# A change to a kernel

A Trainium2 kernel in Tile for eight cores. Each change is traced through the code before it is run; then its result is given, and at the end why.

## The inputs

From the reference program:

~~~python
D_MODEL = 1024
BATCH = 1
SEQ = 1024
DEPTH = 2
ROPE_THETA = 10000.0
QBLOCK = 128
NORM_EPS = 1e-6
NEG_INF = -1e30
MLA_HEADS = 8
MLA_Q_LORA = 384
MLA_KV_LORA = 256
MLA_NOPE = 64
MLA_ROPE = 32
MLA_V = 64
SWA_HEADS = 8
SWA_KV_HEADS = 2
SWA_HD = 64
SWA_WINDOW = 128
DIFF_HEADS = 4
DIFF_HD = 64
FOX_HEADS = 8
FOX_HD = 64
FORGET_BIAS_MEAN = 3.0
EVEN_WIDTH = MLA_HEADS * MLA_V + SWA_HEADS * SWA_HD
ODD_WIDTH = DIFF_HEADS * 2 * DIFF_HD + FOX_HEADS * FOX_HD
EVEN_SPLITS = [MLA_Q_LORA, MLA_KV_LORA, MLA_ROPE, SWA_HEADS * SWA_HD,
               SWA_KV_HEADS * SWA_HD, SWA_KV_HEADS * SWA_HD, EVEN_WIDTH]
ODD_SPLITS = [DIFF_HEADS * 2 * DIFF_HD, DIFF_HEADS * 2 * DIFF_HD, DIFF_HEADS * 2 * DIFF_HD,
              FOX_HEADS * FOX_HD, FOX_HEADS * FOX_HD, FOX_HEADS * FOX_HD, FOX_HEADS, ODD_WIDTH]
EVEN_IN = sum(EVEN_SPLITS)
ODD_IN = sum(ODD_SPLITS)
kernel_name = 'hybrid_mla_swa_diff_fox_block'
_drawn_inputs = setup_float32
def setup_float32(seed: int = 0) -> dict:
    key = jax.random.key(0)
    ks = jax.random.split(key, 20)
    n_even = (DEPTH + 1) // 2
    n_odd = DEPTH // 2
    def nrm(k, shape, std):
        return std * jax.random.normal(k, shape, jnp.float32)
    return {
        'x': nrm(ks[0], (BATCH, SEQ, D_MODEL), 1.0),
        'c': nrm(ks[1], (BATCH, D_MODEL), 1.0),
        'w_ada': nrm(ks[2], (DEPTH, D_MODEL, 3 * D_MODEL), 0.5 * D_MODEL ** -0.5),
        'b_ada': nrm(ks[3], (DEPTH, 3 * D_MODEL), 0.01),
        'g_pre': 1.0 + nrm(ks[4], (DEPTH, D_MODEL), 0.02),
        'g_post': 1.0 + nrm(ks[5], (DEPTH, D_MODEL), 0.02),
        'ev_w_in': nrm(ks[6], (n_even, D_MODEL, EVEN_IN), D_MODEL ** -0.5),
        'ev_q_norm': 1.0 + nrm(ks[7], (n_even, MLA_Q_LORA), 0.02),
        'ev_kv_norm': 1.0 + nrm(ks[8], (n_even, MLA_KV_LORA), 0.02),
        'ev_w_uq': nrm(ks[9], (n_even, MLA_Q_LORA, MLA_HEADS * (MLA_NOPE + MLA_ROPE)), MLA_Q_LORA ** -0.5),
        'ev_w_ukv': nrm(ks[10], (n_even, MLA_KV_LORA, MLA_HEADS * (MLA_NOPE + MLA_V)), MLA_KV_LORA ** -0.5),
        'ev_sinks': nrm(ks[11], (n_even, SWA_HEADS), 0.5),
        'ev_w_out': nrm(ks[12], (n_even, EVEN_WIDTH, D_MODEL), EVEN_WIDTH ** -0.5),
        'od_w_in': nrm(ks[13], (n_odd, D_MODEL, ODD_IN), D_MODEL ** -0.5),
        'od_forget_bias': FORGET_BIAS_MEAN + nrm(ks[14], (n_odd, FOX_HEADS), 0.5),
        'od_lambda': nrm(ks[15], (n_odd, 4, DIFF_HD), 0.1),
        'od_subln': 1.0 + nrm(ks[16], (n_odd, 2 * DIFF_HD), 0.02),
        'od_w_out': nrm(ks[17], (n_odd, ODD_WIDTH, D_MODEL), ODD_WIDTH ** -0.5),
    }
def setup_float32(seed=0):
    import zlib
    import numpy as np
    out = dict(_drawn_inputs(seed))
    spreads = {}
    factors = {'b_ada': 3.006,
     'g_pre': 5.278,
     'g_post': 6.526,
     'ev_q_norm': 8.0,
     'ev_kv_norm': 8.0,
     'ev_sinks': 8.0,
     'od_subln': 8.0}
    for name, (base, spread) in spreads.items():
        noise = np.random.default_rng([zlib.crc32(name.encode()), seed]).standard_normal(out[name].shape)
        drawn = base * np.exp(spread * noise) if base else spread * noise
        out[name] = __import__('jax').numpy.asarray(drawn.astype(out[name].dtype))
    for name, factor in factors.items():
        out[name] = (out[name] * factor).astype(out[name].dtype)
    return out
def setup_inputs():
    return {k: jnp.asarray(v).astype(jnp.bfloat16) for k, v in setup_float32(0).items()}
~~~

## The kernel

This version passes the check below. Parts that the changes do not touch are left out, as marked.

~~~python
import math
import numpy as np
import ml_dtypes
from concourse import mybir
import concourse.bass as bass
from concourse.replica_groups import get_cc_xor_peer_info
BF = mybir.dt.bfloat16
F16 = mybir.dt.float16
F32 = mybir.dt.float32
AX = mybir.AxisListType
ALU = mybir.AluOpType
ACTF = mybir.ActivationFunctionType
GROUPS = [list(range(8))]
SEQ = 1024
NEG = -1e30
EPS = 1e-6
LAM_INIT = 0.8 - 0.6 * math.exp(-0.3 * 1)
CAUSAL = [[7], [0, 1], [6], [2], [5], [3], [4]]
WINDOW = [[0, 1], [2, 3], [4, 5], [6, 7]]
def input_shard_spec():
    ax = ("core_a", "core_b", "hbm")
    return {
        "w_ada": (None, None, ax),
        "b_ada": (None, ax),
    }
def _rope(dim):
# ... lines 27 to 40 left out
    ident = np.eye(128, dtype=np.float16)
    upper = np.triu(np.ones((128, 128), np.float32))
    return trig, cb, ident, upper
def kernel(tc, ins, outs):
    nc = tc.nc
    V, A, G, T, S = nc.vector, nc.scalar, nc.gpsimd, nc.tensor, nc.sync
# ... lines 47 to 53 left out
    with tc.sbuf_pool(name="per", bufs=1) as per, tc.sbuf_pool(name="wk", bufs=2) as wk, \
# ... lines 55 to 58 left out
        def P(shape, dt, name, tag=None):
            return per.tile(shape, dt, name=name, tag=tag or name)
        def W(shape, dt, tag, bufs=None):
            return wk.tile(shape, dt, tag=tag, name=tag, **({} if bufs is None else {"bufs": bufs}))
        def pS(shape, dt=F32):
            return psS.tile(shape, dt, tag="s", name="s")
        def pT(shape, dt=F32):
            return psT.tile(shape, dt, tag="st", name="st")
        def pO(shape, dt=F32):
            return psO.tile(shape, dt, tag="op", name="op")
        def pF(shape, dt=F32):
            return psF.tile(shape, dt, tag="fl", name="fl")
        mod0 = P([128, 8, 3], F32, "mod0")
        mod1 = P([128, 8, 3], F32, "mod1")
        rM = P([128, 8, 322], F16, "rM")
        rS = P([128, 8, 322], F16, "rS")
        rD = P([128, 8, 386], F16, "rD")
        rF = P([128, 8, 324], F16, "rF")
        oM = P([128, 8, 64], F16, "oM")
        oS = P([128, 8, 64], F16, "oS")
        oD = P([128, 8, 128], F16, "oD")
        oF = P([128, 8, 64], F16, "oF")
        xall = P([128, 8, 1024], BF, "xall")
        cw = P([8, 128], BF, "cw")
        S.dma_start(out=cw[:], in_=ins["c"].rearrange("b (k p) -> (b k) p", p=128))
        id8 = P([8, 8], BF, "id8")
        S.dma_start(out=id8[:], in_=id8_d[:])
        wada0 = P([128, 8, 384], BF, "wada0", "wada")
        S.dma_start(out=wada0[:], in_=ins["w_ada"][0].rearrange("(k p) n -> p k n", p=128))
        bv = P([6, 128], BF, "bv")
        S.dma_start(out=bv[:], in_=ins["b_ada"].rearrange("l (k p) -> (l k) p", p=128))
        cb = P([128, 640], BF, "cb")
        S.dma_start(out=cb[:], in_=cb_d[:])
        identB = cb[:, 0:128]
        xo = P([128, 1024], BF, "xo")
        S.dma_start(out=xo[:], in_=ins["x"][0][bass.ds(pid * 128, 128), :])
        ident = P([128, 128], F16, "ident")
        S.dma_start(out=ident[:], in_=ident_d[:])
        gv = P([32, 128], BF, "gv")
        S.dma_start(out=gv[0:16, :], in_=ins["g_pre"].rearrange("l (k p) -> (l k) p", p=128))
        S.dma_start(out=gv[16:32, :], in_=ins["g_post"].rearrange("l (k p) -> (l k) p", p=128))
        trig = P([128, 384], F32, "trig")
        S.dma_start(out=trig[:], in_=trig_d[bass.ds(pid * 128, 128), :])
        latn = P([128, 640], BF, "latn")
        S.dma_start(out=latn[:, 0:384], in_=ins["ev_q_norm"][0:1, :].broadcast_to([128, 384]))
        S.dma_start(out=latn[:, 384:640], in_=ins["ev_kv_norm"][0:1, :].broadcast_to([128, 256]))
# ... lines 105 to 109 left out
        w0g = P([128, 8, 1024], BF, "w0g", "T3")
        wo0 = P([128, 8, 1024], BF, "wo0", "T4")
        wo0d = ins["ev_w_out"][0].rearrange("(k p) n -> p k n", p=128)
        w1d = ins["od_w_in"][0].rearrange("(k p) n -> p k n", p=128)
        w1qk = P([128, 8, 1024], BF, "w1qk")
        wff = P([128, 8, 8], BF, "wff")
        w1f = xall
        nsk = P([128, 1], F32, "nsk")
        sinkb = P([128, 1], BF, "sinkb")
        sinkf = P([128, 1], F32, "sinkf")
# ... lines 120 to 134 left out
        def rsqrt(ss, n, tag):
            width = ss[0].shape[1]
            r = W([128, width], F32, tag)
            t = W([128, width], F32, tag + "t")
            if len(ss) == 2:
                V.scalar_tensor_tensor(t[:], ss[0], n * EPS, ss[1], op0=ALU.add, op1=ALU.add)
            else:
                V.tensor_scalar(t[:], ss[0], n * EPS, None, op0=ALU.add)
            G.tensor_tensor(r[:], t[:], mhalf[:, 0:width], op=ALU.pow)
            return r
# ... lines 145 to 149 left out
        with cc_cm as cc:
            sems = list(cc.sems)
            def after(load, trigger):
                tc.add_manual_dep(load.ins, trigger.ins.name,
                                  mybir.DependencyInfo(mybir.DependencyClass.Sync, mybir.DependencyReason.DATA),
                                  reason="exchange before bulk load")
            def warm_pe(n, pool=None):
                ps = (pool or pF)([128, 512])
                for _ in range(n):
                    T.matmul(ps[:], wz[:, 0:128], wz[:], start=True, stop=True)
            def a2a(dst, src, parts=None):
                sem = sems.pop(0)
                inc = 0
                for p, a, b in parts or [(128, 0, dst.shape[2])]:
                    inc += cc.remote_dma_broadcast_einops(dst[0:p, :, a:b], src[0:p, :, a:b], remote_sem=sem,
                                                          rearrange="R p S f -> S p R f")
                cc.wait_inc(sem, inc, acquire=[dst[:]])
            def allgather(dst, src):
                sem = sems.pop(0)
                inc = cc.remote_dma_broadcast_einops(dst[:], src[:], remote_sem=sem, repeat="R p f -> S p R f")
                cc.wait_inc(sem, inc, acquire=[dst[:]])
            warm_pe(3)
            cps = pO([128, 8], BF)
# ... lines 173 to 184 left out
            def ada_mm(wa, ps):
                for c in range(3):
                    for k in range(8):
                        T.matmul(ps[:, c, :], wa[:, k, c * 128:(c + 1) * 128], cond[:, k, :],
                                 start=(k == 0), stop=(k == 7))
            def ada_send(l, dst, ps):
                m = P([128, 3], F32, f"modme{l}")
                tmp = W([128, 3], F32, "adat")
                V.tensor_tensor(tmp[:], ps[:, :, 0], bcol[:, 3 * l:3 + 3 * l], op=ALU.add)
                last = V.tensor_tensor(m[:], ps[:, :, 1], tmp[:], op=ALU.add)
                allgather(dst, m)
                return last
# ... lines 197 to 218 left out
            A.activation(jk[:, 0:512], xo[:, 0:512], ACTF.Square, accum_out=ssx[:, 0:1])
            V.scalar_tensor_tensor(jk[:, 512:1024], xo[:, 512:1024], 1.0, xo[:, 512:1024], op0=ALU.mult, op1=ALU.mult, accum_out=ssx[:, 1:2])
            r0 = rsqrt([ssx[:, 0:1], ssx[:, 1:2]], 1024, "r0")
            id32 = W([128, 128], F32, "gt")
            V.tensor_scalar(id32[:], ident[:], 32.0, None, op0=ALU.mult)
            gps = pO([128, 32], BF)
            T.transpose(gps[:], gv[:], identB[0:32, 0:32])
            V.tensor_copy(gcol[:], gps[:])
# ... lines 227 to 251 left out
            KO = [0, 4, 1, 5, 2, 6, 3, 7]
            gpr = {}
            def gate_cols(l, modf):
                gc = W([128, 8], F32, "gc")
                G.tensor_tensor(gc[:], modf[:, 16:24], gcol[:, 16 + 8 * l:24 + 8 * l], op=ALU.mult)
                gb = W([128, 8, 128], F16, "gb", bufs=1)
                G.tensor_scalar(gb[:], gc[:].unsqueeze(2).broadcast_to([128, 8, 128]), 32.0, None, op0=ALU.mult)
                gpr[l] = (gb, P([128, 1024], F16, f"gp{l}", "GP"), [])
            def gate_mm(l, b):
                ps = pF([128, 512])
                for k in range(4):
                    T.matmul(ps[:, k * 128:(k + 1) * 128], gpr[l][0][:, 4 * b + k, :], ident[:], start=True, stop=True)
                gpr[l][2].append(ps)
            def gate_ev(l, b):
                A.activation(gpr[l][1][:, b * 512:(b + 1) * 512], gpr[l][2][b][:], ACTF.Identity)
            def proj(ps, lhs, w, a, b, order=None):
                n = w.shape[1]
                order = order or list(range(n))
                for k in order:
                    T.matmul(ps, lhs[:, k, :], w[:, k, a:b], start=(k == order[0]), stop=(k == order[-1]))
# ... lines 272 to 334 left out
            def kT_mm(g):
                for h in range(4):
                    for k in range(2):
                        T.matmul(kTp[g][:, h, :], wkv4[:, k, 4 * g + h, 0:64], latT[:, 3 + k, :], start=(k == 0), stop=(k == 1))
# ... lines 339 to 375 left out
            def pairs_T(zr, H):
                tp = pT([128, H // 2, 128], F16)
                for b in range(H // 2):
                    T.transpose(tp[:, b, :], zr[:, 2 * b:2 * b + 2, :].rearrange("p h d -> p (h d)"), ident[:])
                return tp
            def swa_q():
                tp = pairs_T(zrq, 8)
                sS2 = sS[0:64].rearrange("p (b e) f -> p b e f", e=2)
                A.activation(sS2[:, :, 0, 0:128], tp[0:64], ACTF.Identity)
                A.activation(sS2[:, :, 1, 0:128], tp[64:128], ACTF.Identity)
                rot_k()
            def swa_k():
                tp = pairs_T(zrk, 2)
                for g in range(2):
                    s_ready = A.activation(sS[0:64, 4 * g:4 * g + 4, 128:256], tp[g * 64:(g + 1) * 64].broadcast_to([64, 4, 128]), ACTF.Identity)
                a2a(rS, sS, [(64, 0, 256), (128, 256, 322)])
                after(S.dma_start(out=wada1[:], in_=ins["w_ada"][1].rearrange("(k p) n -> p k n", p=128)), s_ready)
                S.dma_start(out=wo0[:, 0:4, :], in_=wo0d[:, 0:4, :])
                S.dma_start(out=wo0[:, 4:8, :], in_=wo0d[:, 4:8, :])
                gate_cols(0, modf0)
            class Item:
                def __init__(self, blocks, r, arow, naug, qaug, voff, dv, window, emit, after=None):
                    self.blocks, self.r, self.arow, self.naug = blocks, r, arow, naug
                    self.qaug, self.voff, self.dv, self.window, self.emit, self.after = qaug, voff, dv, window, emit, after
                    self.keys = [(i, j) for i in blocks for j in range(max(i - 1, 0) if window else 0, i + 1)]
                    self.i0, self.m = blocks[0], len(blocks)
                def s(self):
                    self.sp = [pS([128, 512]) for _ in range(0, len(self.keys), 4)]
                    red = W([128, 2], F32, "red", bufs=4)
                    todo = []
                    pos = 0
                    for i in self.blocks:
                        js = [j for i_, j in self.keys if i_ == i]
                        for b in range(0, len(js), 4):
                            e = min(b + 4, len(js))
                            t = self.sp[(pos + b) // 4]
                            o = (pos + b) % 4 * 128
                            last = e == len(js)
                            w = (e - b) * 128
                            T.matmul(t[:, o:o + w], self.r[:, i, 0:128], self.r[:, js[b]:js[b] + e - b, 128:256],
                                     start=True, stop=not last)
                            if last:
                                mw = 256 if self.window and len(js) == 2 else 128
                                T.matmul(t[:, o + w - mw:o + w], identB, cb[:, 384 - mw:384], start=False, stop=True)
                            todo.append((i, t, o, w))
                        pos += len(js)
                    direct = not self.window and len(self.keys) <= 4
                    if self.window and len(self.keys) == 4:
                        V.tensor_reduce(red[:], self.sp[0][:].rearrange("p (m k) -> p m k", m=2), axis=AX.X, op=ALU.max, negate=True)
                    else:
                        for n, (i, t, o, w) in enumerate(todo):
                            V.tensor_reduce(self.qaug[:, i, 0:1] if direct else red[:, n:n + 1], t[:, o:o + w],
                                            axis=AX.X, op=ALU.max, negate=True)
                    if self.window:
                        V.tensor_tensor(self.qaug[:, self.i0:self.i0 + self.m, 0], red[:, 0:self.m], nsk[:].broadcast_to([128, self.m]), op=ALU.min)
                    elif not direct:
                        V.tensor_tensor(self.qaug[:, self.i0, 0:1], red[:, 0:1], red[:, 1:2], op=ALU.min)
                def row(self):
                    a, b = self.arow, self.arow + self.naug
                    for n, i in enumerate(self.blocks):
                        T.matmul(self.sp[0][a:b, n * 128:(n + 1) * 128], self.qaug[:, i, :], ident[:], start=True, stop=True)
                    A.activation(self.r[a:b, self.i0:self.i0 + self.m, 0:128],
                                 self.sp[0][a:b, 0:self.m * 128].rearrange("p (m q) -> p m q", m=self.m), ACTF.Identity)
                    if self.window:
                        self.se = W([128, 2], F32, "se", bufs=4)
                        A.activation(self.se[:, 0:self.m], self.qaug[:, self.i0:self.i0 + self.m, 0], ACTF.Exp, bias=sinkf[:])
                def st(self):
                    self.pe = []
                    for b in range(0, len(self.keys), 4):
                        ks = self.keys[b:b + 4]
                        t = pT([128, 4, 128])
                        for n, (i, j) in enumerate(ks):
                            mask = 512 if j == i else 384 if self.window else None
                            T.matmul(t[:, n, :], self.r[:, j, 128:256], self.r[:, i, 0:128], start=True, stop=mask is None)
                            if mask is not None:
                                T.matmul(t[:, n, :], identB, cb[:, mask:mask + 128], start=False, stop=True)
                        p = W([128, 4, 128], BF, "pe", bufs=6)
                        A.activation(p[:, 0:len(ks), :], t[:, 0:len(ks), :], ACTF.Exp)
                        self.pe.append(p)
                def pv(self):
                    m, dv = self.m, self.dv
                    op = pO([128, m, dv + 1])
                    for n, i in enumerate(self.blocks):
                        mine = [(c, j) for c, (i_, j) in enumerate(self.keys) if i_ == i]
                        for c, j in mine:
                            T.matmul(op[:, n, :], self.pe[c // 4][:, c % 4, :], self.r[:, j, self.voff:self.voff + dv + 1],
                                     start=(c == mine[0][0]), stop=(c == mine[-1][0]))
                    den = op[:, :, dv]
                    if self.window:
                        d = W([128, 2], F32, "den")
                        V.tensor_tensor(d[:, 0:m], den, self.se[:, 0:m], op=ALU.add)
                        den = d[:, 0:m]
                    rec = W([128, 2], F32, "rec", bufs=4)
                    V.reciprocal(rec[:, 0:m], den)
                    V.tensor_tensor(self.emit[:, self.i0:self.i0 + m, :], op[:, :, 0:dv],
                                    rec[:, 0:m].unsqueeze(2).broadcast_to([128, m, dv]), op=ALU.mult)
                    if self.after:
                        self.after()
            def pipeline(items, fillers):
                n = len(items)
                for t in range(-2, n + 1):
                    if t + 2 < n:
                        items[t + 2].s()
                    if 0 <= t + 1 < n:
                        items[t + 1].row()
                    if 0 <= t < n:
                        items[t].st()
                    if 0 <= t - 1 < n:
                        items[t - 1].pv()
                    if fillers:
                        for f in fillers.pop(0):
                            f()
                for fs in fillers:
                    for f in fs:
                        f()
            def gate_part(sg, lhs, w, c, n=256):
                box = {}
                def mm():
                    box["z"] = zg = pF([128, n])
                    proj(zg[:], lhs, w, c, c + n)
                def th():
                    box["t"] = t = W([128, n], F32, "gt")
                    A.activation(t[:], box["z"][:], ACTF.Tanh, scale=0.5)
                def ev():
                    V.scalar_tensor_tensor(sg[:, c:c + n], box["t"][:], 1.0, box["z"][:], op0=ALU.add, op1=ALU.mult)
                return mm, th, ev
            def out_T(og, ogT, tiles):
                tp = pT([128, 4, 128], F16)
                for n, k in enumerate(tiles):
                    T.transpose(tp[:, n, :], og[:, k * 128:(k + 1) * 128], ident[:])
                A.activation(ogT[:, tiles[0]:tiles[0] + 4, :], tp[:], ACTF.Identity)
            def out_mm(y, ogT, wo, tiles, first, last):
                for h in range(2):
                    for n, k in enumerate(tiles):
                        T.matmul(y[h][:], ogT[:, k, :], wo[:, k, h * 512:(h + 1) * 512],
                                 start=(first and n == 0), stop=(last and n == 3))
# ... lines 512 to 517 left out
            ogT0 = P([128, 8, 128], F16, "ogT0", "OGT")
            box = {}
            def sent_m():
                a2a(oM, osM)
                after(S.dma_start(out=w1qk[:, :, 0:512], in_=w1d[:, :, 0:512]), cc.last_trigger)
            def sent_s():
                box["w1v"] = w1v = P([128, 8, 1024], BF, "w1v", "T3")
                a2a(oS, osS)
                after(S.dma_start(out=w1qk[:, :, 512:1024], in_=w1d[:, :, 512:1024]), cc.last_trigger)
                S.dma_start(out=w1v[:, :, 0:512], in_=w1d[:, :, 1024:1536])
                for c in range(0, 1024, 512):
                    S.dma_start(out=w1f[:, :, c:c + 512], in_=w1d[:, :, 1536 + c:2048 + c])
                S.dma_start(out=wff[:], in_=w1d[:, :, 3072:3080])
                S.dma_start(out=w1v[:, :, 512:1024], in_=w1d[:, :, 2560:3072])
            def ada1_mm():
                box["aps"] = pF([128, 3, 2])
                ada_mm(wada1, box["aps"])
            def og0_m():
                V.scalar_tensor_tensor(og0[:, 0:512], oM[:].rearrange("p h d -> p (h d)"), 0.5, sg0[:, 0:512], op0=ALU.mult, op1=ALU.mult)
                out_T(og0, ogT0, [0, 1, 2, 3])
            def y0_m():
                box["y0"] = [pF([128, 512]) for _ in range(2)]
                out_mm(box["y0"], ogT0, wo0, [0, 1, 2, 3], True, False)
            its = [Item(b, rM, 96, 1, qaM, 256, 64, False, osM) for b in CAUSAL]
            its[-1].after = sent_m
            its += [Item(b, rS, 64, 1, qaS, 256, 64, True, osS) for b in WINDOW]
            its[-1].after = sent_s
            gm = [gate_part(sg0, h0, w0g, c) for c in range(0, 1024, 256)]
            fills = [[swa_q], [swa_k], [gm[0][0]], [gm[0][1], gm[1][0]], [gm[0][2], gm[1][1], gm[2][0]],
                     [gm[1][2], gm[2][1], gm[3][0]], [gm[2][2], gm[3][1], ada1_mm],
                     [gm[3][2], lambda: ada_send(1, mod1, box["aps"]), lambda: gate_mm(0, 0)],
                     [lambda: gate_ev(0, 0), lambda: gate_mm(0, 1)], [lambda: gate_ev(0, 1)], [], [og0_m], [y0_m]]
            pipeline(its, fills)
            y0 = box["y0"]
            def post_norm(y, gp):
                ss = W([128, 2], F32, "sy")
                jk = W([128, 1024], BF, "junk", bufs=1)
                yg = W([128, 1024], F32, "yg", bufs=1)
                for h in range(2):
                    sl = slice(h * 512, (h + 1) * 512)
                    A.activation(jk[:, sl], y[h][:], ACTF.Square, accum_out=ss[:, h:h + 1])
                    V.tensor_tensor(yg[:, sl], y[h][:], gp[:, sl], op=ALU.mult)
                return yg, rsqrt([ss[:, 0:1], ss[:, 1:2]], 1024, "ry")
# ... lines 561 to 622 left out
            def fox_ev(n, z):
                for e in range(2):
                    dst, src = sF2[:, :, e, n * 128:(n + 1) * 128], z[64 * e:64 * e + 64]
                    if n == 0:
                        A.activation(dst, src, ACTF.Copy, scale=0.125)
                    else:
                        V.tensor_copy(dst, src)
            def d_qk(n):
                tp = pairs_T(zrs[n], 8)
                A.activation(sD2[:, :, 0, n * 128:(n + 1) * 128], tp[0:64], ACTF.Identity)
                return A.activation(sD2[:, :, 1, n * 128:(n + 1) * 128], tp[64:128], ACTF.Identity)
# ... lines 634 to 651 left out
            fl = W([128, 8], F32, "fl")
            A.activation(fl[:], fe[:], ACTF.Ln, bias=1.0)
            A.activation(warm[:], warm[:], ACTF.Tanh)
            fmn = W([128, 8], F32, "fmn")
            V.tensor_scalar(fmn[:], fx[:], 0.0, None, op0=ALU.min)
            fox_ev(1, zfk)
            zv = pS([128, 512])
            proj(zv[:], h1, w1v, 512, 1024)
            lf = W([128, 8], F32, "lf")
            V.tensor_tensor(lf[:], fmn[:], fl[:], op=ALU.subtract)
# ... lines 662 to 665 left out
            for k in range(0, 8, 4):
                after(S.dma_start(out=wo1[:, k:k + 4, :], in_=wo1d[:, k:k + 4, :]), f_ready)
            def fs_sum():
                lg = W([128, 8], F32, "lg")
                G.tensor_tensor(lg[:], rF[:, :, 322], rF[:, :, 323], op=ALU.add)
                pre = W([128, 8], F32, "pre", bufs=1)
                G.memset(pre[:, 0:1], 0.0)
                for j in range(1, 8):
                    G.tensor_tensor(pre[:, j:j + 1], pre[:, j - 1:j], lg[:, j - 1:j], op=ALU.add)
                box["lg"], box["pre"] = lg, pre
            def fs_mm():
                box["fps"] = fps = pF([128, 8])
                T.matmul(fps[:], upper[:], box["lg"][:], start=True, stop=False)
                T.matmul(fps[:], ones32[:], box["pre"][:], start=False, stop=True)
                V.tensor_scalar(kaug[:, :, 1], fps[:], -1.0, None, op0=ALU.mult)
                V.scalar_tensor_tensor(kaug[:, :, 2], fps[:], -1.0, kaug[:, :, 1], op0=ALU.mult, op1=ALU.subtract)
            def fs_row(b):
                def run():
                    kap = pF([128, 4, 128])
                    for j in range(4):
                        T.matmul(kap[64:67, j, :], kaug[:, 4 * b + j, :], ident[:], start=True, stop=True)
                    A.activation(rF[64:67, 4 * b:4 * b + 4, 128:256], kap[64:67], ACTF.Identity)
                return run
            osD = P([128, 8, 128], F16, "osD")
            osF = P([128, 8, 64], F16, "osF")
            qaD = P([128, 8, 1], F16, "qaD")
            sg1 = P([128, 1024], F16, "sg1", "SG")
            og1 = P([128, 1024], F16, "og1", "OG")
            ogT1 = P([128, 8, 128], F16, "ogT1", "OGT")
            its = [Item(b, rD, 64, 1, qaD, 256, 128, False, osD) for b in CAUSAL]
            its[-1].after = lambda: a2a(oD, osD)
            its += [Item(b, rF, 64, 3, qaF, 256, 64, False, osF) for b in CAUSAL]
            its[-1].after = lambda: a2a(oF, osF)
            nlam = P([128, 1], F32, "nlam")
            def lam():
                lt = W([128, 2, 64], F32, "lt", bufs=1)
                lp4 = lamp[:].rearrange("p (a b d) -> p a b d", a=2, b=2)
                V.tensor_tensor(lt[:], lp4[:, :, 0, :], lp4[:, :, 1, :], op=ALU.mult)
                ls = W([128, 2], F32, "ls")
                V.tensor_reduce(ls[:], lt[:], axis=AX.X, op=ALU.add)
                le = W([128, 2], F32, "le")
                A.activation(le[:], ls[:], ACTF.Exp)
                V.tensor_scalar(nlam[:], le[:, 1:2], le[:, 0:1], -LAM_INIT, op0=ALU.subtract, op1=ALU.add)
            sgd = P([128, 4, 128], F16, "sgd")
            def fill_sgd():
                G.tensor_tensor(sgd[:], sg1[:, 0:512].rearrange("p (h d) -> p h d", h=4),
                                sublc[:].unsqueeze(1).broadcast_to([128, 4, 128]), op=ALU.mult)
            def d_combine():
                o4 = oD[:].rearrange("p (h e) f -> p h e f", e=2)
                od = W([128, 4, 128], F32, "od", bufs=1)
                V.scalar_tensor_tensor(od[:], o4[:, :, 1, :], nlam[:], o4[:, :, 0, :], op0=ALU.mult, op1=ALU.add)
                sqd = W([128, 4, 128], F32, "yg", bufs=1)
                G.tensor_tensor(sqd[:], od[:], od[:], op=ALU.mult)
                box["od"], box["sqd"] = od, sqd
            def d_norm():
                ssd = W([128, 4], F32, "ssd")
                V.tensor_reduce(ssd[:], box["sqd"][:], axis=AX.X, op=ALU.add)
                box["rd"] = rsqrt([ssd[:]], 128, "rd")
            def d_scale():
                for h in range(4):
                    V.scalar_tensor_tensor(og1[:, h * 128:(h + 1) * 128], box["od"][:, h, :], box["rd"][:, h:h + 1], sgd[:, h, :], op0=ALU.mult, op1=ALU.mult)
            def y1_d():
                box["y1"] = [pF([128, 512]) for _ in range(2)]
                out_mm(box["y1"], ogT1, wo1, [0, 1, 2, 3], True, False)
            gm = [gate_part(sg1, h1, w1g, c) for c in range(0, 1024, 256)]
            fills = [[gm[0][0]], [lam, gm[0][1], gm[1][0]], [gm[0][2], gm[1][1], fs_sum], [gm[1][2], fs_mm], [fs_row(0), fs_row(1), fill_sgd],
                     [gm[2][0]], [gm[2][1], gm[3][0]], [gm[2][2], gm[3][1], lambda: gate_mm(1, 0)], [gm[3][2], lambda: gate_ev(1, 0), lambda: gate_mm(1, 1)],
                     [lambda: gate_ev(1, 1)], [], [d_combine], [d_norm], [d_scale], [lambda: out_T(og1, ogT1, [0, 1, 2, 3])], [y1_d]]
            pipeline(its, fills)
            y1 = box["y1"]
            V.scalar_tensor_tensor(og1[:, 512:1024].rearrange("p (h d) -> p h d", h=8), oF[:], 0.5,
                                   sg1[:, 512:1024].rearrange("p (h d) -> p h d", h=8), op0=ALU.mult, op1=ALU.mult)
            out_T(og1, ogT1, [4, 5, 6, 7])
            out_mm(y1, ogT1, wo1, [4, 5, 6, 7], False, True)
            yg, r = post_norm(y1, gpr[1][1])
# ... lines 741 to 744 left out
            for arm in tc.SwitchCoreId([mybir.EngineType.Pool], n=128):
                rank = arm.logical % 8
                for sl, sem in zip(cols, recv):
# ... lines 748 to 751 left out
                    else:
                        total = sum(bin(get_cc_xor_peer_info(arm.logical + r_, r_).peer_dma_mask).count("1") for r_ in range(1, 8))
                        cc.wait_inc(sem, total, acquire=[xall[:, 1:8, sl]])
            od_ = outs[0][0].rearrange("(r p) d -> p r d", p=128)
            for sl in cols:
                after(S.dma_start(out=od_[:, :, sl], in_=xall[:, :, sl]), x2_ready)
~~~

## The check

Each version is built for the chip and then run in the instruction-level simulator with its race detector on. The run must end, and the outputs must be finite and agree with the reference within bounds. A version can fail by a data race, a semaphore race, a deadlock, NaN or inf, wrong values, a read of memory that it has not written, or a refusal by the build. The simulator fills memory that was never written with NaN and refuses most reads of bytes that still belong to an earlier tile. Tile gives a tile its slot at its first write; tiles of one tag take their slots in the order in which the code first writes them, while other ready work may be reordered; a deadlock over slots is found when the kernel is built.

## Change 1, to the kernel above

~~~diff
--- before.py
+++ after.py
@@ -15,8 +15,7 @@
 NEG = -1e30
 EPS = 1e-6
 LAM_INIT = 0.8 - 0.6 * math.exp(-0.3 * 1)
-CAUSAL = [[7], [0, 1], [6], [2], [5], [3], [4]]
-WINDOW = [[0, 1], [2, 3], [4, 5], [6, 7]]
+LOW, MID, TOP = [0, 1, 2, 3], [4, 5], [6, 7]
 def input_shard_spec():
     ax = ("core_a", "core_b", "hbm")
     return {
@@ -219,7 +218,7 @@
             A.activation(jk[:, 0:512], xo[:, 0:512], ACTF.Square, accum_out=ssx[:, 0:1])
             V.scalar_tensor_tensor(jk[:, 512:1024], xo[:, 512:1024], 1.0, xo[:, 512:1024], op0=ALU.mult, op1=ALU.mult, accum_out=ssx[:, 1:2])
             r0 = rsqrt([ssx[:, 0:1], ssx[:, 1:2]], 1024, "r0")
-            id32 = W([128, 128], F32, "gt")
+            id32 = W([128, 128], F32, "gt", bufs=1)
             V.tensor_scalar(id32[:], ident[:], 32.0, None, op0=ALU.mult)
             gps = pO([128, 32], BF)
             T.transpose(gps[:], gv[:], identB[0:32, 0:32])
@@ -383,7 +382,6 @@
                 sS2 = sS[0:64].rearrange("p (b e) f -> p b e f", e=2)
                 A.activation(sS2[:, :, 0, 0:128], tp[0:64], ACTF.Identity)
                 A.activation(sS2[:, :, 1, 0:128], tp[64:128], ACTF.Identity)
-                rot_k()
             def swa_k():
                 tp = pairs_T(zrk, 2)
                 for g in range(2):
@@ -391,110 +389,110 @@
                 a2a(rS, sS, [(64, 0, 256), (128, 256, 322)])
                 after(S.dma_start(out=wada1[:], in_=ins["w_ada"][1].rearrange("(k p) n -> p k n", p=128)), s_ready)
                 S.dma_start(out=wo0[:, 0:4, :], in_=wo0d[:, 0:4, :])
-                S.dma_start(out=wo0[:, 4:8, :], in_=wo0d[:, 4:8, :])
                 gate_cols(0, modf0)
-            class Item:
-                def __init__(self, blocks, r, arow, naug, qaug, voff, dv, window, emit, after=None):
-                    self.blocks, self.r, self.arow, self.naug = blocks, r, arow, naug
-                    self.qaug, self.voff, self.dv, self.window, self.emit, self.after = qaug, voff, dv, window, emit, after
-                    self.keys = [(i, j) for i in blocks for j in range(max(i - 1, 0) if window else 0, i + 1)]
-                    self.i0, self.m = blocks[0], len(blocks)
-                def s(self):
-                    self.sp = [pS([128, 512]) for _ in range(0, len(self.keys), 4)]
-                    red = W([128, 2], F32, "red", bufs=4)
-                    todo = []
-                    pos = 0
-                    for i in self.blocks:
-                        js = [j for i_, j in self.keys if i_ == i]
+            def tiled(pieces):
+                tiles = []
+                for p in sorted(pieces, key=lambda p: -len(p[2])):
+                    for t in tiles:
+                        if sum(len(q[2]) for q in t) + len(p[2]) <= 4:
+                            t.append(p)
+                            break
+                    else:
+                        tiles.append([p])
+                return tiles
+            class Att:
+                def __init__(self, r, arow, naug, qaug, voff, dv, window, emit):
+                    self.r, self.arow, self.naug = r, arow, naug
+                    self.qaug, self.voff, self.dv, self.window, self.emit = qaug, voff, dv, window, emit
+                    self.se, self.p = {}, {}
+                def keys(self, i):
+                    return list(range(max(i - 1, 0) if self.window else 0, i + 1))
+                def s(self, blocks):
+                    i0, m = blocks[0], len(blocks)
+                    wide = not self.window and len(self.keys(blocks[-1])) > 4
+                    red = W([128, 4], F32, "red", bufs=4)
+                    pieces = []
+                    for i in blocks:
+                        js = self.keys(i)
                         for b in range(0, len(js), 4):
-                            e = min(b + 4, len(js))
-                            t = self.sp[(pos + b) // 4]
-                            o = (pos + b) % 4 * 128
-                            last = e == len(js)
-                            w = (e - b) * 128
-                            T.matmul(t[:, o:o + w], self.r[:, i, 0:128], self.r[:, js[b]:js[b] + e - b, 128:256],
-                                     start=True, stop=not last)
-                            if last:
+                            pieces.append((i, b // 4, js[b:b + 4]))
+                    tiles = tiled(pieces)
+                    def one(tile):
+                        t = pS([128, 512])
+                        o, todo = 0, []
+                        for i, c, js in tile:
+                            w = len(js) * 128
+                            diag = js[-1] == i
+                            T.matmul(t[:, o:o + w], self.r[:, i, 0:128], self.r[:, js[0]:js[-1] + 1, 128:256],
+                                     start=True, stop=not diag)
+                            if diag:
                                 mw = 256 if self.window and len(js) == 2 else 128
                                 T.matmul(t[:, o + w - mw:o + w], identB, cb[:, 384 - mw:384], start=False, stop=True)
-                            todo.append((i, t, o, w))
-                        pos += len(js)
-                    direct = not self.window and len(self.keys) <= 4
-                    if self.window and len(self.keys) == 4:
-                        V.tensor_reduce(red[:], self.sp[0][:].rearrange("p (m k) -> p m k", m=2), axis=AX.X, op=ALU.max, negate=True)
-                    else:
-                        for n, (i, t, o, w) in enumerate(todo):
-                            V.tensor_reduce(self.qaug[:, i, 0:1] if direct else red[:, n:n + 1], t[:, o:o + w],
-                                            axis=AX.X, op=ALU.max, negate=True)
+                            todo.append((i - i0 + c * m, o, w))
+                            o += w
+                        if len(todo) == 2 and todo[0][2] == todo[1][2] and todo[1][0] == todo[0][0] + 1:
+                            todo = [(todo[0][0], 0, o, 2)]
+                        for n, o, w, *two in todo:
+                            m2 = two[0] if two else 1
+                            direct = not (wide or self.window)
+                            dst = self.qaug[:, i0 + n:i0 + n + m2, 0] if direct else red[:, n:n + m2]
+                            V.tensor_reduce(dst, t[:, o:o + w].rearrange("p (m k) -> p m k", m=m2), axis=AX.X, op=ALU.max, negate=True)
+                    def last(tile):
+                        one(tile)
+                        if self.window:
+                            V.tensor_tensor(self.qaug[:, i0:i0 + m, 0], red[:, 0:m], nsk[:].broadcast_to([128, m]), op=ALU.min)
+                        elif wide:
+                            V.tensor_tensor(self.qaug[:, i0:i0 + m, 0], red[:, 0:m], red[:, m:2 * m], op=ALU.min)
+                    return [lambda t=t: one(t) for t in tiles[:-1]] + [lambda: last(tiles[-1])]
+                def row(self, blocks):
+                    a, b, i0, m = self.arow, self.arow + self.naug, blocks[0], len(blocks)
+                    t = pS([128, 512])
+                    for n, i in enumerate(blocks):
+                        T.matmul(t[a:b, n * 128:(n + 1) * 128], self.qaug[:, i, :], ident[:], start=True, stop=True)
+                    A.activation(self.r[a:b, i0:i0 + m, 0:128], t[a:b, 0:m * 128].rearrange("p (m q) -> p m q", m=m), ACTF.Identity)
                     if self.window:
-                        V.tensor_tensor(self.qaug[:, self.i0:self.i0 + self.m, 0], red[:, 0:self.m], nsk[:].broadcast_to([128, self.m]), op=ALU.min)
-                    elif not direct:
-                        V.tensor_tensor(self.qaug[:, self.i0, 0:1], red[:, 0:1], red[:, 1:2], op=ALU.min)
-                def row(self):
-                    a, b = self.arow, self.arow + self.naug
-                    for n, i in enumerate(self.blocks):
-                        T.matmul(self.sp[0][a:b, n * 128:(n + 1) * 128], self.qaug[:, i, :], ident[:], start=True, stop=True)
-                    A.activation(self.r[a:b, self.i0:self.i0 + self.m, 0:128],
-                                 self.sp[0][a:b, 0:self.m * 128].rearrange("p (m q) -> p m q", m=self.m), ACTF.Identity)
-                    if self.window:
-                        self.se = W([128, 2], F32, "se", bufs=4)
-                        A.activation(self.se[:, 0:self.m], self.qaug[:, self.i0:self.i0 + self.m, 0], ACTF.Exp, bias=sinkf[:])
-                def st(self):
-                    self.pe = []
-                    for b in range(0, len(self.keys), 4):
-                        ks = self.keys[b:b + 4]
+                        self.se[i0] = W([128, 4], F32, "se", bufs=2)
+                        A.activation(self.se[i0][:, 0:m], self.qaug[:, i0:i0 + m, 0], ACTF.Exp, bias=sinkf[:])
+                def st(self, blocks):
+                    ks = [(i, j) for i in blocks for j in self.keys(i)]
+                    def one(part):
                         t = pT([128, 4, 128])
-                        for n, (i, j) in enumerate(ks):
+                        for n, (i, j) in enumerate(part):
                             mask = 512 if j == i else 384 if self.window else None
                             T.matmul(t[:, n, :], self.r[:, j, 128:256], self.r[:, i, 0:128], start=True, stop=mask is None)
                             if mask is not None:
                                 T.matmul(t[:, n, :], identB, cb[:, mask:mask + 128], start=False, stop=True)
                         p = W([128, 4, 128], BF, "pe", bufs=6)
-                        A.activation(p[:, 0:len(ks), :], t[:, 0:len(ks), :], ACTF.Exp)
-                        self.pe.append(p)
-                def pv(self):
-                    m, dv = self.m, self.dv
+                        A.activation(p[:, 0:len(part), :], t[:, 0:len(part), :], ACTF.Exp)
+                        for n, key in enumerate(part):
+                            self.p[key] = p[:, n, :]
+                    return [lambda b=b: one(ks[b:b + 4]) for b in range(0, len(ks), 4)]
+                def pv(self, blocks):
+                    m, dv, i0 = len(blocks), self.dv, blocks[0]
                     op = pO([128, m, dv + 1])
-                    for n, i in enumerate(self.blocks):
-                        mine = [(c, j) for c, (i_, j) in enumerate(self.keys) if i_ == i]
-                        for c, j in mine:
-                            T.matmul(op[:, n, :], self.pe[c // 4][:, c % 4, :], self.r[:, j, self.voff:self.voff + dv + 1],
-                                     start=(c == mine[0][0]), stop=(c == mine[-1][0]))
+                    for n, i in enumerate(blocks):
+                        js = self.keys(i)
+                        for j in js:
+                            T.matmul(op[:, n, :], self.p[i, j], self.r[:, j, self.voff:self.voff + dv + 1],
+                                     start=(j == js[0]), stop=(j == js[-1]))
                     den = op[:, :, dv]
                     if self.window:
-                        d = W([128, 2], F32, "den")
-                        V.tensor_tensor(d[:, 0:m], den, self.se[:, 0:m], op=ALU.add)
+                        d = W([128, 4], F32, "den")
+                        V.tensor_tensor(d[:, 0:m], den, self.se[i0][:, 0:m], op=ALU.add)
                         den = d[:, 0:m]
-                    rec = W([128, 2], F32, "rec", bufs=4)
+                    rec = W([128, 4], F32, "rec", bufs=4)
                     V.reciprocal(rec[:, 0:m], den)
-                    V.tensor_tensor(self.emit[:, self.i0:self.i0 + m, :], op[:, :, 0:dv],
+                    V.tensor_tensor(self.emit[:, i0:i0 + m, :], op[:, :, 0:dv],
                                     rec[:, 0:m].unsqueeze(2).broadcast_to([128, m, dv]), op=ALU.mult)
-                    if self.after:
-                        self.after()
-            def pipeline(items, fillers):
-                n = len(items)
-                for t in range(-2, n + 1):
-                    if t + 2 < n:
-                        items[t + 2].s()
-                    if 0 <= t + 1 < n:
-                        items[t + 1].row()
-                    if 0 <= t < n:
-                        items[t].st()
-                    if 0 <= t - 1 < n:
-                        items[t - 1].pv()
-                    if fillers:
-                        for f in fillers.pop(0):
-                            f()
-                for fs in fillers:
-                    for f in fs:
-                        f()
-            def gate_part(sg, lhs, w, c, n=256):
+            def gate_part(sg, lhs, w, c, n=512):
                 box = {}
-                def mm():
-                    box["z"] = zg = pF([128, n])
-                    proj(zg[:], lhs, w, c, c + n)
+                def mm(k0, k1):
+                    if k0 == 0:
+                        box["z"] = pF([128, n])
+                    for k in range(k0, k1):
+                        T.matmul(box["z"][:], lhs[:, k, :], w[:, k, c:c + n], start=(k == 0), stop=(k == 7))
                 def th():
-                    box["t"] = t = W([128, n], F32, "gt")
+                    box["t"] = t = W([128, n], F32, "gt", bufs=1)
                     A.activation(t[:], box["z"][:], ACTF.Tanh, scale=0.5)
                 def ev():
                     V.scalar_tensor_tensor(sg[:, c:c + n], box["t"][:], 1.0, box["z"][:], op0=ALU.add, op1=ALU.mult)
@@ -519,11 +517,12 @@
             box = {}
             def sent_m():
                 a2a(oM, osM)
-                after(S.dma_start(out=w1qk[:, :, 0:512], in_=w1d[:, :, 0:512]), cc.last_trigger)
+                after(S.dma_start(out=wo0[:, 4:8, :], in_=wo0d[:, 4:8, :]), cc.last_trigger)
             def sent_s():
                 box["w1v"] = w1v = P([128, 8, 1024], BF, "w1v", "T3")
                 a2a(oS, osS)
-                after(S.dma_start(out=w1qk[:, :, 512:1024], in_=w1d[:, :, 512:1024]), cc.last_trigger)
+                after(S.dma_start(out=w1qk[:, :, 0:512], in_=w1d[:, :, 0:512]), cc.last_trigger)
+                S.dma_start(out=w1qk[:, :, 512:1024], in_=w1d[:, :, 512:1024])
                 S.dma_start(out=w1v[:, :, 0:512], in_=w1d[:, :, 1024:1536])
                 for c in range(0, 1024, 512):
                     S.dma_start(out=w1f[:, :, c:c + 512], in_=w1d[:, :, 1536 + c:2048 + c])
@@ -538,16 +537,71 @@
             def y0_m():
                 box["y0"] = [pF([128, 512]) for _ in range(2)]
                 out_mm(box["y0"], ogT0, wo0, [0, 1, 2, 3], True, False)
-            its = [Item(b, rM, 96, 1, qaM, 256, 64, False, osM) for b in CAUSAL]
-            its[-1].after = sent_m
-            its += [Item(b, rS, 64, 1, qaS, 256, 64, True, osS) for b in WINDOW]
-            its[-1].after = sent_s
-            gm = [gate_part(sg0, h0, w0g, c) for c in range(0, 1024, 256)]
-            fills = [[swa_q], [swa_k], [gm[0][0]], [gm[0][1], gm[1][0]], [gm[0][2], gm[1][1], gm[2][0]],
-                     [gm[1][2], gm[2][1], gm[3][0]], [gm[2][2], gm[3][1], ada1_mm],
-                     [gm[3][2], lambda: ada_send(1, mod1, box["aps"]), lambda: gate_mm(0, 0)],
-                     [lambda: gate_ev(0, 0), lambda: gate_mm(0, 1)], [lambda: gate_ev(0, 1)], [], [og0_m], [y0_m]]
-            pipeline(its, fills)
+            mla = Att(rM, 96, 1, qaM, 256, 64, False, osM)
+            swa = Att(rS, 64, 1, qaS, 256, 64, True, osS)
+            (mm0, th0, ev0), (mm1, th1, ev1) = (gate_part(sg0, h0, w0g, c) for c in (0, 512))
+            for f in mla.s(LOW):
+                f()
+            swa_q()
+            mla.row(LOW)
+            sA, sB, tL, tA, tB = mla.s(TOP), mla.s(MID), mla.st(LOW), mla.st(TOP), mla.st(MID)
+            sA[0]()
+            rot_k()
+            sA[1]()
+            tL[0]()
+            tL[1]()
+            sA[2]()
+            tL[2]()
+            swa_k()
+            sA[3]()
+            mm0(0, 4)
+            mla.pv(LOW)
+            mm0(4, 8)
+            sB[0]()
+            mla.row(TOP)
+            sB[1]()
+            th0()
+            tA[0]()
+            tA[1]()
+            sB[2]()
+            mm1(0, 2)
+            tA[2]()
+            mm1(2, 4)
+            tA[3]()
+            mm1(4, 6)
+            mla.row(MID)
+            mla.pv(TOP)
+            mm1(6, 8)
+            tB[0]()
+            ev0()
+            sW, sX, tW, tX = swa.s(LOW), swa.s(MID + TOP), swa.st(LOW), swa.st(MID + TOP)
+            sW[0]()
+            tB[1]()
+            sW[1]()
+            tB[2]()
+            th1()
+            swa.row(LOW)
+            mla.pv(MID)
+            sent_m()
+            sX[0]()
+            sX[1]()
+            tW[0]()
+            tW[1]()
+            swa.row(MID + TOP)
+            ev1()
+            swa.pv(LOW)
+            ada1_mm()
+            tX[0]()
+            tX[1]()
+            gate_mm(0, 0)
+            swa.pv(MID + TOP)
+            sent_s()
+            ada_send(1, mod1, box["aps"])
+            gate_ev(0, 0)
+            gate_mm(0, 1)
+            gate_ev(0, 1)
+            og0_m()
+            y0_m()
             y0 = box["y0"]
             def post_norm(y, gp):
                 ss = W([128, 2], F32, "sy")
@@ -655,7 +709,7 @@
             fmn = W([128, 8], F32, "fmn")
             V.tensor_scalar(fmn[:], fx[:], 0.0, None, op0=ALU.min)
             fox_ev(1, zfk)
-            zv = pS([128, 512])
+            zv = pO([128, 512])
             proj(zv[:], h1, w1v, 512, 1024)
             lf = W([128, 8], F32, "lf")
             V.tensor_tensor(lf[:], fmn[:], fl[:], op=ALU.subtract)
@@ -674,14 +728,14 @@
                     G.tensor_tensor(pre[:, j:j + 1], pre[:, j - 1:j], lg[:, j - 1:j], op=ALU.add)
                 box["lg"], box["pre"] = lg, pre
             def fs_mm():
-                box["fps"] = fps = pF([128, 8])
+                box["fps"] = fps = pS([128, 8])
                 T.matmul(fps[:], upper[:], box["lg"][:], start=True, stop=False)
                 T.matmul(fps[:], ones32[:], box["pre"][:], start=False, stop=True)
                 V.tensor_scalar(kaug[:, :, 1], fps[:], -1.0, None, op0=ALU.mult)
                 V.scalar_tensor_tensor(kaug[:, :, 2], fps[:], -1.0, kaug[:, :, 1], op0=ALU.mult, op1=ALU.subtract)
             def fs_row(b):
                 def run():
-                    kap = pF([128, 4, 128])
+                    kap = pS([128, 4, 128])
                     for j in range(4):
                         T.matmul(kap[64:67, j, :], kaug[:, 4 * b + j, :], ident[:], start=True, stop=True)
                     A.activation(rF[64:67, 4 * b:4 * b + 4, 128:256], kap[64:67], ACTF.Identity)
@@ -692,10 +746,8 @@
             sg1 = P([128, 1024], F16, "sg1", "SG")
             og1 = P([128, 1024], F16, "og1", "OG")
             ogT1 = P([128, 8, 128], F16, "ogT1", "OGT")
-            its = [Item(b, rD, 64, 1, qaD, 256, 128, False, osD) for b in CAUSAL]
-            its[-1].after = lambda: a2a(oD, osD)
-            its += [Item(b, rF, 64, 3, qaF, 256, 64, False, osF) for b in CAUSAL]
-            its[-1].after = lambda: a2a(oF, osF)
+            dif = Att(rD, 64, 1, qaD, 256, 128, False, osD)
+            fox = Att(rF, 64, 3, qaF, 256, 64, False, osF)
             nlam = P([128, 1], F32, "nlam")
             def lam():
                 lt = W([128, 2, 64], F32, "lt", bufs=1)
@@ -727,11 +779,86 @@
             def y1_d():
                 box["y1"] = [pF([128, 512]) for _ in range(2)]
                 out_mm(box["y1"], ogT1, wo1, [0, 1, 2, 3], True, False)
-            gm = [gate_part(sg1, h1, w1g, c) for c in range(0, 1024, 256)]
-            fills = [[gm[0][0]], [lam, gm[0][1], gm[1][0]], [gm[0][2], gm[1][1], fs_sum], [gm[1][2], fs_mm], [fs_row(0), fs_row(1), fill_sgd],
-                     [gm[2][0]], [gm[2][1], gm[3][0]], [gm[2][2], gm[3][1], lambda: gate_mm(1, 0)], [gm[3][2], lambda: gate_ev(1, 0), lambda: gate_mm(1, 1)],
-                     [lambda: gate_ev(1, 1)], [], [d_combine], [d_norm], [d_scale], [lambda: out_T(og1, ogT1, [0, 1, 2, 3])], [y1_d]]
-            pipeline(its, fills)
+            (mm0, th0, ev0), (mm1, th1, ev1) = (gate_part(sg1, h1, w1g, c) for c in (0, 512))
+            sL, sA, sB, tL, tA, tB = (f(g) for f in (dif.s, dif.st) for g in (LOW, TOP, MID))
+            for f in sL:
+                f()
+            mm0(0, 4)
+            dif.row(LOW)
+            mm0(4, 8)
+            sA[0]()
+            sA[1]()
+            tL[0]()
+            tL[1]()
+            th0()
+            sA[2]()
+            tL[2]()
+            sA[3]()
+            fs_sum()
+            mm1(0, 4)
+            dif.pv([0, 1])
+            dif.row(TOP)
+            mm1(4, 8)
+            sB[0]()
+            dif.pv([2, 3])
+            sB[1]()
+            tA[0]()
+            tA[1]()
+            sB[2]()
+            fs_mm()
+            tA[2]()
+            tA[3]()
+            ev0()
+            th1()
+            lam()
+            dif.row(MID)
+            dif.pv(TOP)
+            fs_row(0)()
+            fs_row(1)()
+            fill_sgd()
+            tB[0]()
+            tB[1]()
+            tB[2]()
+            sL, sA, sB, tL, tA, tB = (f(g) for f in (fox.s, fox.st) for g in (LOW, TOP, MID))
+            sL[0]()
+            sL[1]()
+            dif.pv(MID)
+            a2a(oD, osD)
+            sL[2]()
+            ev1()
+            gate_mm(1, 0)
+            fox.row(LOW)
+            sA[0]()
+            gate_ev(1, 0)
+            sA[1]()
+            tL[0]()
+            gate_mm(1, 1)
+            tL[1]()
+            sA[2]()
+            tL[2]()
+            sA[3]()
+            gate_ev(1, 1)
+            fox.pv(LOW)
+            fox.row(TOP)
+            sB[0]()
+            d_combine()
+            sB[1]()
+            tA[0]()
+            tA[1]()
+            sB[2]()
+            tA[2]()
+            d_norm()
+            tA[3]()
+            fox.row(MID)
+            fox.pv(TOP)
+            d_scale()
+            tB[0]()
+            tB[1]()
+            out_T(og1, ogT1, [0, 1, 2, 3])
+            tB[2]()
+            fox.pv(MID)
+            a2a(oF, osF)
+            y1_d()
             y1 = box["y1"]
             V.scalar_tensor_tensor(og1[:, 512:1024].rearrange("p (h d) -> p h d", h=8), oF[:], 0.5,
                                    sg1[:, 512:1024].rearrange("p (h d) -> p h d", h=8), op0=ALU.mult, op1=ALU.mult)
~~~

### Trace

1. The diff, hunk by hunk.
 - `CAUSAL` and `WINDOW` become `LOW, MID, TOP`.
 - `id32` (tag "gt") takes `bufs=1`.
 - `rot_k()` leaves `swa_q`; the second half of the `wo0` load leaves `swa_k`.
 - `Item` and `pipeline` become `tiled` and `Att`, whose `s`, `row`, `st`, `pv` use tags "s", "st", "op", "pe", "red", "se", "den", "rec".
 - `gate_part` goes to 512 columns (tags "fl", "gt").
 - `sent_m` loads `wo0[:, 4:8]`; `sent_s` loads all of `w1qk`.
 - The even layer gets a hand-written schedule.
 - `zv` moves to `pO`, and `fps` and `kap` to `pS`.
 - The odd layer gets a hand-written schedule.

2. `tiled` by hand, causal. LOW: pieces of 1, 2, 3, 4 keys sort to 3, 2, 1, 0 and pack as [3], [2, 0], [1], so 3 tiles. TOP: (6,c0)=4, (6,c1)=3, (7,c0)=4, (7,c1)=4 give four tiles, the last being (6,c1). MID: (4,c0)=4, (5,c0)=4, then (5,c1)=2 with (4,c1)=1, so three tiles. The schedules call `sL[0..2]`, `sA[0..3]`, `sB[0..2]`, and a loop runs MLA's LOW. Every closure is called, and `last` comes last each time.

3. Do the reduced columns land correctly? The index is `i - i0 + c * m`. TOP, m=2: (6,c0)→0, (7,c0)→1, (7,c1)→3, (6,c1)→2. `red[:, 0:m]` min `red[:, m:2 * m]` then pairs 0 with 2 and 1 with 3, the two halves of each block. MID's shared tile holds indices 3 and 2 of widths 256 and 128, so the merge test fails and two reductions run. LOW is not wide, since `keys(3)` has 4 entries; it writes `qaug` directly. The columns agree with their readers.

4. Window. LOW keys number 1, 2, 2, 2 and pack as [1, 2], [3, 0]. In the first, widths are 256 and 256 and indices 1 and 2, so it merges to (1, 0, 512, 2) and writes `red[:, 1:3]`. The second writes columns 3 and 0. `MID + TOP` packs as [4, 5], [6, 7] and writes 0:2 and 2:4. All four columns exist before the `min` over `red[:, 0:m]`, and `red` is now 4 wide. Block 0 has mask width 128, the others 256, as before.

5. Could one group's `start=True` damage another in its bank? The Trainium skill's PSUM page says `first_mm` clears the bits of the whole bank on the written quadrants, but not the data. In `one`, each piece's masked matmul finishes its group before the next piece starts. In `pv`, block n finishes before n+1 starts, and no earlier key needs a later "pe" part than a later key does. PE completes matmuls in program order. The split gate sums `mm0(0, 4)`, `mm0(4, 8)` own a "fl" bank, with start only at k=0.

6. Bank sizes. Op tiles: m=4, dv=64 gives 4·65·4 = 1040 bytes. The Diff head with m=4 would be 4·129·4 = 2064, over 2048; the schedule calls `dif.pv([0, 1])` and `dif.pv([2, 3])`, 1032 bytes each. `zv`, `kap` and the gate tile are 2048 bytes exactly.

7. Does `pv` find its probabilities? `self.p[key]` is filled by `st`. LOW's 10 keys make 3 parts, TOP's 15 make 4, MID's 11 make 3, window LOW's 7 make 2, `MID + TOP`'s 8 make 2. The calls are tL 0–2, tA 0–3, tB 0–2, tW 0–1, tX 0–1. Each `pv` follows its full set. `self.se` is keyed 0 and 4, matching the `i0` of the two window `pv` calls.

8. "pe" has 6 slots. MLA: three for LOW, released by `mla.pv(LOW)` before `tA[0]`; four for TOP, released before `tB[0]`. Diff: both LOW `pv` calls precede `tA[0]`, and `dif.pv(TOP)` precedes `tB[0]`; `dif.pv(MID)` precedes Fox's `tL[0]`. At most four tiles are live, so no first write needs a release that comes later.

9. "fl" slots. The pool's count is in a left-out line; the old code held two `y0` tiles together, so there are at least 2. Even layer: z0 and z1 are live until `ev0` and `ev1`; both precede `ada1_mm` and `gate_mm(0, 0)`. `ada_send` reads `aps` before `gate_mm(0, 1)`. Both gate evictions precede `y0`. Odd layer: `fps` and `kap` are written between `mm1` and `ev1`, which would have needed a third "fl" slot; they are now in `pS`. `gate_mm(1, 0)` follows `ev1`. Two slots suffice.

10. In the hand-written schedules, "s" tiles are each written, then reduced or evicted within one closure, so none is held across calls. `zv` in "op" comes before any odd-layer `pv`; its eviction is in left-out lines. "gt" with one slot: `th0`, `ev0`, `th1`, `ev1` keep that order in both layers, and `id32`'s visible use comes earlier. Its bytes: formerly 2·1024, now 2048.

11. Query rows: must `s` read `r[:, i, 0:128]` before `row` fills it? Each `row(g)` follows every `s` closure of g, and each `st` follows its `row`, checked for all four heads. Other groups' rows use other `i`; keys sit in columns 128:256. Fox's key rows come from `fs_row(0)` and `fs_row(1)`, before `sL[0]` of Fox, after `fs_sum` and `fs_mm`.

12. Moved work. `rot_k()` runs before `swa_k`, which reads `zrk`. `wo0[:, 4:8]` is written in `sent_m`; `y0_m` reads only 0–3. `fill_sgd` reads `sg1[:, 0:512]` after `ev0`, and `lam` writes `nlam` before `d_combine`. `w1v` takes "T3" from `w0g` after `mm1(6, 8)`.

13. Exchanges. `ada_send(1)` now pops its semaphore after oM and oS rather than before. Each exchange has its own semaphore, and all cores run the same order, so no wait can be met by another's increments. Every emit is complete before its send: osM after LOW, TOP, MID; osS after both groups; osD and osF after all eight blocks.

14. Operands. `qaug[:, a:b, 0]` as a reduce output is a strided SBUF write on VectorE with one PSUM input. `row` writes partitions 96 or 64, column-tile starts. New names do not shadow `sS`, `sM` or `rF`.

15. Nothing found leads to a failure. The riskiest new access is the two-slot "fl" ring in the odd layer, closed by `fps = pS([128, 8])`, `kap = pS([128, 4, 128])` and `ev1()` before `gate_mm(1, 0)`. Left-out lines (pool sizes, the reader of `zv`) leave some doubt. The forecast is a pass.

Verdict before the run: it passes the check (chance of passing: 82 in 100).

### Result

The version passed the check.

## Why change 1 passed

A near version deadlocked:

~~~text
concourse.bass_interp.DeadlockException: Deadlock detected!
Tile gt_1346 (needed by I-1347, InstActivation from kernel.py::496) is waiting for a slot of tag 'gt' (without tag= or offset=, a tile's tag is its name) of pool 'wk' (bufs=1); all of that tag's slots are held by gt_1239.
If the tiles on a line above must be live at the same time, raise bufs= for their tag or give some of them another tag.
Core 0, ins I-1353, InstActivation from kernel.py::759 deadlocked waiting for instruction I-1347, InstActivation from kernel.py::496 to start in instruction I-1353
[cut]
~~~

From that version to this one:

~~~diff
--- before.py
+++ after.py
@@ -809,4 +809,5 @@
             tA[2]()
             tA[3]()
+            ev0()
             th1()
             lam()
@@ -815,5 +816,4 @@
             fs_row(0)()
             fs_row(1)()
-            ev0()
             fill_sgd()
             tB[0]()
~~~

The tightest place is tag "gt". `gate_part` now takes `t = W([128, n], F32, "gt", bufs=1)`, so both halves share one slot. A second `th` can write only after the first half's `ev`, the reader of `box["t"]`, has released it. In the odd layer the schedule runs `th0()`, then `ev0()` directly before `th1()`, then `ev1()`, so one slot serves; the even layer also places `ev0()` before `th1()`.

The near version had `ev0()` after `fs_row(1)()`, behind `th1()` and `lam()`. Its message says `gt_1346`, needed by I-1347, waits for the slot held by `gt_1239` (bufs=1). Counted from the diff's hunk headers, line 496 is the Tanh in `gate_part` and line 759 is `A.activation(le[:], ls[:], ACTF.Exp)` in `lam`. So I-1347 is the Tanh of `th1`, and I-1353, stuck behind it on ScalarE, is that Exp. Then `nlam`'s `V.tensor_scalar` lacks `le`, and the late `ev0`, queued after it on VectorE, cannot release `gt_1239`. This VectorE half of the cycle is read from the order of the code; the printed part of the message does not show it.

The deciding rule is one slot per "gt" tile until its last reader is done: from the code's `bufs=1` and the message. That ScalarE and VectorE queues are strict FIFO comes from the Trainium skill's PSUM page. Being a deadlock found at build, it left no program for a chip.

The trace in hindsight. Step 10 decided it: `th0`, `ev0`, `th1`, `ev1` keep that order in both layers, which is what one "gt" slot needs.

Step 9 is false in "`fps` and `kap` are written between `mm1` and `ev1`, which would have needed a third "fl" slot". That holds for `fps`, since `fs_mm()` precedes `ev0()`. `fs_row` runs after `ev0()`, when only the second half's tile is live, so a `kap` tile would have been the second. Step 15 repeats `kap` as a closing line and ranks "fl" above "gt", the ring that the near version broke.

Step 9 inferred the unprinted size of the "fl" pool, at least 2, from the `y0` tiles, and step 10 rested on the unprinted eviction of `zv`. The pass settles both for this schedule.

To carry over. When a hand-written schedule replaces a pipeline and a tag drops to one slot, check for each pair of tiles that the earlier one's last reader is issued before the later one's first write. If not, see whether that reader sits behind work that waits on the blocked engine, as `ev0`, by the order of the code, did behind `lam`.
